# A change to a kernel

A Trainium2 kernel in raw Bass. Each change is traced through the code before it is run; then its result is given, and at the end why.

## The inputs

From the reference program:

~~~python
D_MODEL = 1024
BATCH = 1
SEQ = 1024
DEPTH = 2
GRID_W = 64
CTX_LEN = 256
HEAD_DIM = 64
A_HEADS = 8
A_KV_HEADS = 2
WINDOW = 128
A_BLOCK = 128
A_WIDTH = A_HEADS * HEAD_DIM
A_KV_WIDTH = A_KV_HEADS * HEAD_DIM
A_IN = A_WIDTH + 2 * A_KV_WIDTH
B_GROUPS = 8
B_WIDTH = 512
B_GROUP_DIM = B_WIDTH // B_GROUPS
CHUNK = 128
AB_IN = A_IN + 2 * B_WIDTH
AB_OUT = A_WIDTH + B_WIDTH
C_HEADS = 16
C_WIDTH = C_HEADS * HEAD_DIM
NA_ROWS = 8
NA_COLS = 16
NA_COL_BLOCK = 16
NA_KEY_COLS = 32
RPB_R = 2 * NA_ROWS - 1
RPB_C = 2 * NA_COLS - 1
D_FF = 4 * D_MODEL
ROPE_BASE = 10000.0
LN_EPS = 1e-5
NEG_INF = -1e30
DEEPNORM_ALPHA = (2 * DEPTH) ** 0.25
DEEPNORM_BETA = (8 * DEPTH) ** -0.25
N_EVEN = (DEPTH + 1) // 2
N_ODD = DEPTH // 2
kernel_name = 'hybrid_window_gmlp_natten_prefix_dit'
_drawn_inputs = setup_inputs
def setup_inputs(seed: int = 0) -> dict:
    key = jax.random.key(seed)
    ks = jax.random.split(key, 24)
    f32 = jnp.float32
    def nrm(k, shape, scale):
        return jax.random.normal(k, shape, f32) * scale
    return {
        'x': nrm(ks[0], (BATCH, SEQ, D_MODEL), 1.0),
        'c': nrm(ks[1], (BATCH, D_MODEL), 1.0),
        'ctx': nrm(ks[2], (BATCH, CTX_LEN, D_MODEL), 1.0),
        'c_ctx': nrm(ks[3], (D_MODEL,), 1.0),
        'w_mod': nrm(ks[4], (DEPTH, D_MODEL, 6 * D_MODEL), 0.5 * D_MODEL ** -0.5),
        'b_mod': nrm(ks[5], (DEPTH, 6 * D_MODEL), 0.02),
        'ab_w_in': nrm(ks[6], (N_EVEN, D_MODEL, AB_IN), D_MODEL ** -0.5),
        'a_sink': nrm(ks[7], (N_EVEN, A_HEADS), 1.0),
        'b_ln_g': 1.0 + nrm(ks[8], (N_EVEN, B_WIDTH), 0.02),
        'b_ln_b': nrm(ks[9], (N_EVEN, B_WIDTH), 0.02),
        'b_ws': nrm(ks[10], (N_EVEN, B_GROUPS, CHUNK, CHUNK), CHUNK ** -0.5),
        'b_bs': 1.0 + nrm(ks[11], (N_EVEN, B_GROUPS, CHUNK), 0.02),
        'ab_w_out': nrm(ks[12], (N_EVEN, AB_OUT, D_MODEL), DEEPNORM_BETA * AB_OUT ** -0.5),
        'c_w_in': nrm(ks[13], (N_ODD, D_MODEL, 3 * C_WIDTH), D_MODEL ** -0.5),
        'c_rpb': nrm(ks[14], (N_ODD, C_HEADS, RPB_R, RPB_C), 0.1),
        'c_w_out': nrm(ks[15], (N_ODD, C_WIDTH, D_MODEL), DEEPNORM_BETA * C_WIDTH ** -0.5),
        'ln1_g': 1.0 + nrm(ks[16], (DEPTH, D_MODEL), 0.02),
        'ln1_b': nrm(ks[17], (DEPTH, D_MODEL), 0.02),
        'mlp_w1': nrm(ks[18], (DEPTH, D_MODEL, D_FF), D_MODEL ** -0.5),
        'mlp_w2': nrm(ks[19], (DEPTH, D_FF, D_MODEL), DEEPNORM_BETA * D_FF ** -0.5),
        'ln2_g': 1.0 + nrm(ks[20], (DEPTH, D_MODEL), 0.02),
        'ln2_b': nrm(ks[21], (DEPTH, D_MODEL), 0.02),
    }
def setup_inputs(seed=0):
    import zlib
    import numpy as np
    out = dict(_drawn_inputs(seed))
    spreads = {}
    factors = {'ctx': 5.439,
     'b_mod': 3.33,
     'a_sink': 64.0,
     'b_ln_g': 61.98,
     'b_ln_b': 61.028,
     'b_bs': 62.104,
     'c_rpb': 64.0}
    for name, (base, spread) in spreads.items():
        noise = np.random.default_rng([zlib.crc32(name.encode()), seed]).standard_normal(out[name].shape)
        drawn = base * np.exp(spread * noise) if base else spread * noise
        out[name] = jnp.asarray(drawn.astype(out[name].dtype))
    for name, factor in factors.items():
        out[name] = (out[name] * factor).astype(out[name].dtype)
    return out
~~~

## The kernel

This version passes the check below. Parts that the changes do not touch are left out, as marked.

~~~python
import numpy as np
import concourse.bass as bass
from concourse import mybir
F32 = mybir.dt.float32
F32R = mybir.dt.float32r
ALU = mybir.AluOpType
ACT = mybir.ActivationFunctionType
AXX = mybir.AxisListType.X
P = 128
D = 1024
KT = D // P
SEQ, CTX = 1024, 256
# ... lines 13 to 22 left out
GRID_W, NA_ROWS, NA_COLS = 64, 8, 16
RPB_R, RPB_C = 2 * NA_ROWS - 1, 2 * NA_COLS - 1
GRID_R, BLK = SEQ // GRID_W, P // (SEQ // GRID_W)
# ... lines 26 to 68 left out
def stage_modulation(nc, io, k):
    sb = Place(nc, "mod")
# ... lines 71 to 76 left out
    s_silu, s_tr, s_col, s_mm, s_add, s_turn, s_mod = [k.sem(f"mod_{x}") for x in ("silu", "tr", "col", "mm", "add", "turn", "mod")]
# ... lines 78 to 136 left out
def mod_columns(k, batch, half, bank):
# ... lines 138 to 140 left out
    dst = k.mod[:, layer, at:at + 8, :].rearrange("p (q j) c -> p q j c", q=2)
# ... lines 142 to 144 left out
def stage_rows(nc, io, k, layer, kind):
# ... lines 146 to 179 left out
    s_dve, s_std, s_g, s_b, s_tr, s_mod, s_hh, s_hl = [sem(x) for x in ("dve", "std", "g", "b", "tr", "mod", "hh", "hl")]
# ... lines 181 to 197 left out
    with nc.Block() as block:
# ... lines 199 to 257 left out
        def _(act):
# ... lines 259 to 263 left out
            def modulate(t):
# ... lines 265 to 267 left out
                for j in range(KT):
                    col = lambda part: k.mod[:, next_layer, part * KT + j, cond(t):cond(t) + 1]
# ... lines 270 to 307 left out
        def _(dve):
# ... lines 309 to 315 left out
            def split_ht(t):
# ... lines 317 to 320 left out
                for (lo, src_of), (hi, _) in zip(placed(k.htl, t), placed(k.hth, t)):
                    a = dve.tensor_tensor(lo, src_of(modt[:, t % mbuf, :, :]), f32(hi), ALU.subtract)
# ... lines 323 to 416 left out
                            pe.wait_ge(s_low, t + 1)
                        for half in range(2):
                            n = slice(half * 512, half * 512 + 512)
                            o = k.bank[2 * (t % 2) + half][:, :]
                            pe.matmul(o, cath[:, t % 2, kt, :], wh[:, kt, n], start=kt == 0, stop=False)
                            pe.matmul(o, cath[:, t % 2, kt, :], wl[:, kt, n], start=False, stop=False)
                            i = pe.matmul(o, catl[:, t % 2, kt, :], wh[:, kt, n], start=False, stop=kt == KT - 1)
                    i.then_inc(s_yps, 1)
                if not last:
                    if kind == 1:
                        if t >= 1:
                            transposes(t - 1)
                    else:
                        transposes(t)
            if kind == 1:
                transposes(tiles - 1)
def stage_window(nc, io, k):
    tag = "a0"
    sb = Place(nc, tag, k.after_ht)
    G, S = 4, TOK // P
    N = G * S
    W = 3 * P + CTX
    RING = 5
    raw, wh, wl = {}, {}, {}
    raw["q"] = sb("rawq", [P, KT, P])
    wh["q"], wl["q"] = sb("wqh", [P, KT, P], F32R), sb("wql", [P, KT, P], F32R)
    qh, ql = sb("qh", [P, TOK], F32R), sb("ql", [P, TOK], F32R)
    kh, kl = sb("kh", [P, TOK], F32R), sb("kl", [P, TOK], F32R)
    v = sb("v", [P, S, P])
    ao = sb("ao", [P, 2, P])
    at_sx = sb.at
    sx = sb("sx", [P, 2, 2, 648])
    ptt = sb("ptt", [P, 2, 5, P])
    small = sb("small", [P, 2, 2, 4])
    rc, rs = sb("rc", [P, SEQ]), sb("rs", [P, SEQ])
    xq, t1, t2, rot = [sb(x, [P, 512]) for x in ("xq", "t1", "t2", "rot")]
    band, sink = sb("band", [P, 3 * P]), sb("sink", [P, 8])
    tabm, tabr = sb("tabm", [P, 2, 648]), sb("tabr", [P, 2, 520])
    at_ring = sb.at
    ring = [sb(f"ring{i}", [P, QUAD * PIECE]) for i in range(RING)]
    at_mrow = sb.at
    mrow, brow = sb("mrow", [P, PIECE]), sb("brow", [P, PIECE])
    head = Place(nc, "a0h", at_ring + 2 * QUAD * PIECE * 4)
    for x in "kv":
        raw[x], wh[x], wl[x] = head(f"raw{x}", [P, KT, P]), head(f"w{x}h", [P, KT, P], F32R), head(f"w{x}l", [P, KT, P], F32R)
    assert head.at <= at_mrow
    vt = nc.alloc_sbuf_tensor_at("a0h_vt", [P, TOK], F32, offset=at_sx)
    late = Place(nc, "a0g", at_ring)
    gwh, gwl = late("gwh", [P, 4, KT, P], F32R), late("gwl", [P, 4, KT, P], F32R)
    graw = late("graw", [P, 2, KT, P])
    assert late.at <= at_mrow
    gout = late("gout", [P, 2, 512])
    sem = lambda n: k.sem(f"a0_{n}")
    s_tab, s_skew, s_table, s_mid = sem("tab"), sem("skew"), sem("table"), sem("mid")
    s_raw = {x: sem(f"raw_{x}") for x in "kqv"}
    s_high, s_low = {x: sem(f"high_{x}") for x in "kqv"}, {x: sem(f"low_{x}") for x in "kqv"}
    s_proj, s_x, s_rot, s_hi, s_lo, s_vtr, s_v, s_zero = [sem(x) for x in ("proj", "x", "rot", "hi", "lo", "vtr", "v", "zero")]
    s_qk, s_max, s_exp, s_rec, s_p = [sem(x) for x in ("qk", "max", "exp", "rec", "p")]
    s_ta, s_tb, s_tc, s_pa, s_pb, s_pc, s_pv, s_o = [sem(x) for x in ("ta", "tb", "tc", "pa", "pb", "pc", "pv", "o")]
    s_st = [sem("st0"), sem("st1")]
    s_ring = [sem(f"ring{i}") for i in range(RING)]
    s_clear, s_brow, s_mm, s_add, s_turn, s_mod, s_gate = [sem(x) for x in ("clear", "brow", "mm", "add", "turn", "mod", "gate")]
    s_graw = [sem("graw0"), sem("graw1")]
    s_ghigh, s_glow, s_gproj, s_gout = [sem(x) for x in ("ghigh", "glow", "gproj", "gout")]
    s_gst = [sem("gst0"), sem("gst1")]
    token_groups = groups_of(TOK)
    SCORE_A, SCORE_B = k.pair[0], k.pair[1]
# ... lines 484 to 503 stand in the diff
    turned = lambda g: groups[g][0] != "v" and tokens(g)[0] < SEQ
    lows = [sum(x[0] != "v" for x in groups[:g]) for g in range(len(groups) + 1)]
    rots = [sum(turned(x) for x in range(g)) for g in range(len(groups) + 1)]
# ... lines 507 to 513 stand in the diff
        if t >= XT:
            return 512, [(512, SEQ, CTX)], [XT, XT + 1]
        if t == XT - 1:
            return 256, [(256, SEQ, CTX), (512, (t - 1) * P, 2 * P)], [XT, XT + 1, t - 1, t]
        if t == 0:
            return 256, [(256, 0, 2 * P), (512, SEQ, CTX)], [0, 1, XT, XT + 1]
        return 128, [(128, (t - 1) * P, 3 * P), (512, SEQ, CTX)], [t - 1, t, t + 1, XT, XT + 1]
    def table(hh, t):
        n = P * len(layout(t)[2]) + 1
        return tabr[:, hh, 0:n] if t == XT - 1 else tabm[:, hh, W + 1 - n:W + 1]
    fives = [sum(len(layout(unit(m)[1])[2]) > 4 for m in range(n)) for n in range(N + 1)]
    w_view = io["ab_w_in"][0].rearrange("(k p) n -> p k n", p=P)
    raw_count = lambda kind, it: (32 if kind == "q" else 16) * (it + 1)
    with nc.Block() as block:
        @block.sync
        def _(sp):
            def weights(kind, it):
                if it:
                    sp.wait_ge(s_low[kind], it)
                if kind == "q":
                    for hh in range(2):
                        col = it * HD + hh * 256
                        sp.dma_start(raw[kind][:, :, hh * HD:(hh + 1) * HD], w_view[:, :, col:col + HD]).then_inc(s_raw[kind], 16)
                else:
                    col = 512 + P * "kv".index(kind)
                    sp.dma_start(raw[kind][:, :, :], w_view[:, :, col:col + P]).then_inc(s_raw[kind], 16)
            def skew_column(c):
                src = bass.AP(tensor=k.rp_dram.tensor, offset=(GRID_R - 1) * RP_W + BLK - 1 - c,
                              ap=[[RP_W * RP_W, 16], [-RP_W, GRID_R], [1, GRID_R * RP_W]])
                sp.dma_start(k.skew_dram.rearrange("h (r c) i -> c h r i", c=BLK)[c], src).then_inc(s_skew, 16)
            def store(n):
                it, t = unit(n)
                sp.wait_ge(s_o, n + 1)
                sp.dma_start(k.cat_dram.rearrange("(a g d) t -> g a d t", a=4, g=4)[it, 0:2, :, t * P:(t + 1) * P],
                             ao[:, n % 2, :]).then_inc(s_st[n % 2], 16)
            def chunk(i):
                if i < 2:
                    pass
                elif i < RING:
                    sp.wait_ge(s_proj, 6)
                else:
                    sp.wait_ge(s_mm, i - RING + 1)
                sp.dma_start(ring[i % RING][:, :], mod_weights(io, i // KT + 1, i % KT)).then_inc(s_ring[i % RING], 16)
            def biases(b):
                if b == 1:
                    sp.wait_ge(s_clear, 1)
                else:
                    sp.wait_ge(s_add, b - 1)
                for q in range(QUAD):
                    sp.dma_start(brow[quad(q), :], mod_bias(io, b, q)).then_inc(s_brow, 16)
            def gate_store(b):
                sp.wait_ge(s_add, b)
                q0, g = gate_rows[b]
                for q in (q0, q0 + 1):
                    j = 4 * (q - q0)
                    sp.dma_start(k.gate_dram[g // 2, g % 2].rearrange("(j c) p -> c j p", c=2)[:, j:j + 4, :],
                                 mrow[quad(q), :].rearrange("c (j p) -> c j p", p=P)).then_inc(s_gate, 16)
            def gate_weights(u):
                if u < 2:
                    sp.wait_ge(s_mm, CHUNKS)
                else:
                    sp.wait_ge(s_glow, u - 1)
# ... lines 576 to 582 stand in the diff
            for kind in "kvq":
                weights(kind, 0)
            sp.dma_start(rc[:, :], io["rope_c"]).then_inc(s_tab, 16)
            sp.dma_start(rs[:, :], io["rope_s"]).then_inc(s_tab, 16)
            sp.dma_start(band[:, :], io["band"]).then_inc(s_tab, 16)
            sp.dma_start(sink[:, :], bass.AP(tensor=io["a_sink"].tensor, offset=0, ap=[[0, P], [1, 8]])).then_inc(s_tab, 16)
            for i in range(2):
                chunk(i)
            biases(1)
            weights("q", 1)
            for i in range(2, RING):
                chunk(i)
            for n in range(N + 1):
# ... lines 596 to 602 stand in the diff
                    if b < 5:
                        biases(b + 1)
                    else:
                        gate_weights(0)
                        gate_weights(1)
                if n in first:
                    beside(first[n])
                if n:
                    store(n - 1)
                if n in second:
                    beside(second[n])
                if n in q_splits and q_splits[n] + 1 < G:
                    weights("q", q_splits[n] + 1)
                for u in gate_splits.get(n, ()):
                    if u + 2 < 8:
                        gate_weights(u + 2)
                if n in skews:
                    skew_column(skews[n])
            sp.wait_ge(s_skew, 16 * BLK)
            for i in range(2):
                sp.wait_ge(s_st[i], 16 * (N // 2))
                sp.wait_ge(s_gst[i], 16 * S)
            sp.wait_ge(s_gate, 16 * 8)
        @block.gpsimd
        def _(pool):
            pool.memset(brow[:, :], 0.0).then_inc(s_clear, 1)
            for hh in range(2):
                pool.memset(tabm[:, hh, 3 * P:W], 0.0)
                i = pool.memset(tabr[:, hh, 0:CTX], 0.0)
            i.then_inc(s_table, 1)
            pool.wait_ge(s_tab, 64)
            for hh in range(2):
                pool.tensor_copy(tabm[:, hh, 0:3 * P], band[:, :])
                pool.tensor_copy(tabr[:, hh, CTX:CTX + 2 * P], band[:, 0:2 * P])
            for it in range(G):
                if it:
                    pool.wait_ge(s_max, 2 * S * it)
                for hh in range(2):
                    one = sink[:, 4 * hh + it:4 * hh + it + 1]
                    pool.tensor_copy(tabm[:, hh, W:W + 1], one)
                    i = pool.tensor_copy(tabr[:, hh, 2 * CTX:2 * CTX + 1], one)
                i.then_inc(s_mid, 1)
        @block.scalar
        def _(act):
            def split(kind, it):
                act.wait_ge(s_raw[kind], raw_count(kind, it))
                if it:
                    act.wait_ge(s_proj, kind_done[kind, it - 1])
                src, dst = raw[kind][:, :, :], wh[kind][:, :, :]
                if kind == "v":
                    act.activation(dst, src, ACT.Copy).then_inc(s_high[kind], 1)
                    return
                src = src.rearrange("p k (h i e) -> p (k h) e i", h=2, e=2)
                dst = dst.rearrange("p k (h e i) -> p (k h) e i", h=2, e=2)
                for e in range(2):
                    i = act.activation(dst[:, :, e, :], src[:, :, e, :], ACT.Copy)
                i.then_inc(s_high[kind], 1)
            def take(g):
                a, n = tokens(g)
                act.wait_ge(s_proj, g + 1)
                if rots[g]:
                    act.wait_ge(s_rot, 3 * rots[g] - 1)
                act.activation(xq[:, 0:n], bank_of(g)[:, 0:n], ACT.Copy).then_inc(s_x, 1)
            def high(g):
                kind, it, j = groups[g]
                a, n = tokens(g)
                x = bank_of(g)[:, 0:n]
                if turned(g):
                    act.wait_ge(s_rot, 3 * (rots[g] + 1))
                    x = rot[:, 0:n]
                else:
                    act.wait_ge(s_proj, g + 1)
                if kind == "v":
                    act.activation(vt[:, a:a + n], x, ACT.Copy).then_inc(s_hi, 1)
                elif kind == "k":
                    act.activation(kh[:, a:a + n], x, ACT.Copy).then_inc(s_hi, 1)
                else:
                    act.activation(qh[:, a:a + n], x, ACT.Copy, scale=HD ** -0.5).then_inc(s_hi, 1)
            def exps(n):
                keys = P * len(layout(unit(n)[1])[2]) + 1
                for hh in range(2):
                    act.wait_ge(s_max, 2 * n + hh + 1)
                    x, sm = sx[:, n % 2, hh, 0:keys], small[:, n % 2, hh, :]
                    act.activation(x, x, ACT.Exp, bias=sm[:, 0:1], scale=-1.0, accum_out=sm[:, 1:2]).then_inc(s_exp, 1)
            def evacuate(n):
                m = min(4, len(layout(unit(n)[1])[2]))
                act.wait_ge(s_ta, n + 1)
                if n:
                    act.wait_ge(s_pv, n)
                act.activation(ptt[:, 0, 0:m, :], TA[:, 0:m * P].rearrange("p (j q) -> p j q", q=P), ACT.Copy).then_inc(s_pa, 1)
            def out(n):
                act.wait_ge(s_pv, n + 1)
                if n >= 2:
# ... lines 696 to 702 stand in the diff
                    else:
                        high(i)
                elif kind == "gate":
                    act.wait_ge(s_gproj, i + 1)
                    if i == 0:
                        act.wait_ge(s_mod, 10)
                        act.wait_ge(s_gate, 16 * 8)
                    if i >= 2:
                        act.wait_ge(s_gst[i % 2], 16 * (i // 2))
                    act.activation(gout[:, i % 2, :], BESIDE[:, :], ACT.Copy).then_inc(s_gout, 1)
            for kind in "kvq":
                split(kind, 0)
            for g in range(HEAD):
                if turned(g):
                    take(g)
                high(g)
            for n in range(N + 1):
                late = n in first
                if n and not late:
                    evacuate(n - 1)
                if n < N:
                    exps(n)
                if n in parted_at:
                    high(parted_at[n])
                if n and late:
                    evacuate(n - 1)
                if n in first:
                    beside(first[n])
                if n:
                    out(n - 1)
                if n in second:
                    beside(second[n])
                if n in q_splits:
                    split("q", q_splits[n])
                for u in gate_splits.get(n, ()):
                    act.wait_ge(s_graw[u % 2], 16 * (u // 2 + 1))
                    if u >= 4:
                        act.wait_ge(s_gproj, S)
                    act.activation(gwh[:, u % 4, :, :], graw[:, u % 2, :, :], ACT.Copy).then_inc(s_ghigh, 1)
        @block.vector
        def _(dve):
            k.clear_last(dve)
            def split(kind, it):
                dve.wait_ge(s_high[kind], it + 1)
                src, dst, h = raw[kind][:, :, :], wl[kind][:, :, :], f32(wh[kind][:, :, :])
                if kind == "v":
                    dve.tensor_tensor(dst, src, h, ALU.subtract).then_inc(s_low[kind], 1)
                    return
                src = src.rearrange("p k (h i e) -> p (k h) e i", h=2, e=2)
                dst = dst.rearrange("p k (h e i) -> p (k h) e i", h=2, e=2)
                h = h.rearrange("p k (h e i) -> p (k h) e i", h=2, e=2)
                for e in range(2):
                    i = dve.tensor_tensor(dst[:, :, e, :], src[:, :, e, :], h[:, :, e, :], ALU.subtract)
                i.then_inc(s_low[kind], 1)
            def rotate(g):
                a, n = tokens(g)
                c = 3 * rots[g]
                dve.wait_ge(s_x, rots[g] + 1)
                if c:
                    last = max(x for x in range(g) if turned(x))
                    dve.wait_ge(s_hi, last + 1)
                    dve.wait_ge(s_lo, lows[last] + 1)
                dve.tensor_tensor(t1[:, 0:n], xq[:, 0:n], rc[:, a:a + n], ALU.mult).then_inc(s_rot, 1)
                for qd in range(4):
                    o, x = slice(32 * (qd ^ 1), 32 * (qd ^ 1) + 32), slice(32 * qd, 32 * qd + 32)
                    i = dve.tensor_tensor(t2[o, 0:n], xq[x, 0:n], rs[x, a:a + n], ALU.mult)
                i.then_inc(s_rot, 1)
                dve.wait_ge(s_rot, c + 2)
                dve.tensor_tensor(rot[:, 0:n], t1[:, 0:n], t2[:, 0:n], ALU.add).then_inc(s_rot, 1)
            def low(g):
# ... lines 773 to 775 left out
                if turned(g):
                    dve.wait_ge(s_rot, 3 * rots[g] + 3)
                    x = rot[:, 0:n]
                dve.wait_ge(s_hi, g + 1)
                if kind == "k":
                    dve.tensor_tensor(kl[:, a:a + n], x, f32(kh[:, a:a + n]), ALU.subtract).then_inc(s_lo, 1)
                else:
                    dve.scalar_tensor_tensor(out=ql[:, a:a + n], in0=x, scalar=HD ** -0.5, in1=f32(qh[:, a:a + n]),
                                             op0=ALU.mult, op1=ALU.subtract).then_inc(s_lo, 1)
            def values_in(j):
                a, n = token_groups[j]
                dve.wait_ge(s_vtr, j + 1)
                dve.tensor_copy(v[:, a // P:(a + n) // P, :], k.bank[4 + j][:, 0:n].rearrange("p (j q) -> p j q", q=P)).then_inc(s_v, 1)
            def maxima(n):
                it, t = unit(n)
                dve.wait_ge(s_qk, n + 1)
                if n >= 2:
                    dve.wait_ge(s_exp, 2 * n - 2)
                if n % S == 0:
                    dve.wait_ge(s_mid, it + 1)
                at, _, tiles = layout(t)
                keys = P * len(tiles) + 1
                for hh, two in enumerate((SCORE_A, SCORE_B)):
                    sm = small[:, n % 2, hh, :]
                    dve.tensor_tensor_reduce(sx[:, n % 2, hh, 0:keys], two[:, at:at + keys], table(hh, t), -1.0, 3.0e38,
                                             ALU.add, ALU.min, sm[:, 0:1]).then_inc(s_max, 1)
            def evacuate(n):
                count = len(layout(unit(n)[1])[2])
                m = min(4, count)
                dve.wait_ge(s_tb, n + 1)
                dve.tensor_copy(ptt[:, 1, 0:m, :], TB[:, 0:m * P].rearrange("p (j q) -> p j q", q=P)).then_inc(s_pb, 1)
                if count > 4:
                    dve.wait_ge(s_tc, fives[n] + 1)
                    dve.tensor_copy(ptt[:, :, 4, :], TC[:, 0:2 * P].rearrange("p (j q) -> p j q", q=P)).then_inc(s_pc, 1)
            def normalise(n):
                keys = P * len(layout(unit(n)[1])[2])
                for hh in range(2):
                    x, sm = sx[:, n % 2, hh, 0:keys], small[:, n % 2, hh, :]
                    dve.wait_ge(s_exp, 2 * n + hh + 1)
                    dve.reciprocal(sm[:, 2:3], sm[:, 1:2]).then_inc(s_rec, 1)
                    dve.wait_ge(s_rec, 2 * n + hh + 1)
                    dve.tensor_scalar(x, x, sm[:, 2:3], None, ALU.mult).then_inc(s_p, 1)
            def mod_rows(b):
                dve.wait_ge(s_mm, KT * b)
                dve.wait_ge(s_brow, 16 * QUAD * b)
                if b > 1:
                    dve.wait_ge(s_turn, b - 1)
                    dve.wait_ge(s_gate, 16 * 2 * sum(x < b for x in gate_rows))
                dve.tensor_tensor(mrow[0:ROWS4, :], BESIDE[0:ROWS4, :], brow[0:ROWS4, :], ALU.add).then_inc(s_add, 1)
            def mod_parts(b):
                dve.wait_ge(s_turn, b)
                for half in range(2):
                    dst, src, plus = mod_columns(k, b, half, BESIDE)
                    dve.tensor_scalar(dst, src, plus, None, ALU.add).then_inc(s_mod, 1)
            for kind in "kvq":
                split(kind, 0)
            dve.wait_ge(s_tab, 64)
            for g in range(HEAD):
                if turned(g):
                    rotate(g)
                if groups[g][0] != "v":
                    low(g)
            for j in range(3):
                values_in(j)
            dve.wait_ge(s_hi, HEAD)
            dve.memset(SCORE_A[:, 768:769], 0.0)
            dve.memset(SCORE_B[:, 768:769], 0.0).then_inc(s_zero, 1)
            dve.wait_ge(s_table, 1)
            for n in range(N + 1):
                late = n in first
                if n < N:
# ... lines 847 to 853 stand in the diff
                if not late and n < N:
                    normalise(n)
                if n in parted_at:
                    low(parted_at[n])
                if n in first and first[n][0] == "q" and not turned(first[n][1]):
                    low(first[n][1])
                if n in rotated_at:
                    rotate(rotated_at[n])
                if n in second and second[n][0] == "turn":
                    mod_parts(second[n][1])
                if n in q_splits:
                    split("q", q_splits[n])
                for u in gate_splits.get(n, ()):
                    dve.wait_ge(s_ghigh, u + 1)
                    dve.tensor_tensor(gwl[:, u % 4, :, :], graw[:, u % 2, :, :], f32(gwh[:, u % 4, :, :]), ALU.subtract).then_inc(s_glow, 1)
        @block.tensor
        def _(pe):
            def bank_free(g):
                before = [x for x in range(g) if x % 4 == g % 4]
                if before and groups[before[-1]][0] == "v":
                    pe.wait_ge(s_hi, before[-1] + 1)
                elif before and turned(before[-1]):
                    pe.wait_ge(s_x, rots[before[-1]] + 1)
                elif before:
                    pe.wait_ge(s_lo, lows[before[-1]] + 1)
# ... lines 879 to 885 stand in the diff
                    pe.wait_ge(s_lo, lows[i] + 1)
                elif kind == "mod":
                    pe.wait_ge(s_add, i)
                elif kind == "turn":
                    pe.wait_ge(s_mod, 2 * i)
                else:
                    pe.wait_ge(s_gout, i + 1)
            def job(g, begin, end):
                kind, it, j = groups[g]
                a, n = tokens(g)
                if begin == 0 and j == 0:
                    pe.wait_ge(s_low[kind], it + 1)
                o = bank_of(g)[:, 0:n]
                for kt in range(begin, end):
                    mv_h, mv_l = k.hth[:, kt, a:a + n], k.htl[:, kt, a:a + n]
                    pe.matmul(o, wh[kind][:, kt, :], mv_h, start=kt == 0, stop=False)
                    pe.matmul(o, wh[kind][:, kt, :], mv_l, start=False, stop=False)
                    i = pe.matmul(o, wl[kind][:, kt, :], mv_h, start=False, stop=kt == KT - 1)
                if end == KT:
                    i.then_inc(s_proj, 1)
            def gating(i, begin, end):
                ts = slice(i % S * P, (i % S + 1) * P)
                if begin == 0 and i % S == 0:
                    pe.wait_ge(s_glow, 4 * (i // S + 1))
                for kt in range(begin, end):
                    pe.matmul(BESIDE[:, :], k.hth[:, kt, ts], gwh[:, :, kt, :], start=kt == 0, stop=False)
                    pe.matmul(BESIDE[:, :], k.hth[:, kt, ts], gwl[:, :, kt, :], start=False, stop=False)
# ... lines 913 to 920 stand in the diff
                        x = pe.matmul(BESIDE[quad(q), :], k.ccol[:, kt:2 * KT:KT], ring[i % RING][:, q * PIECE:(q + 1) * PIECE],
                                      start=kt == 0, stop=kt == KT - 1)
                    x.then_inc(s_mm, 1)
            def turn_rows(b):
                for j in range(4):
                    x = pe.transpose(BESIDE[:, j * P:j * P + ROWS4], mrow[0:ROWS4, j * P:(j + 1) * P], k.ident[0:ROWS4, 0:ROWS4])
                x.then_inc(s_turn, 1)
            def turn_values(j):
                a, n = token_groups[j]
                pe.wait_ge(s_hi, 3 + j + 1)
                for i in range(n // P):
                    x = pe.transpose(k.bank[4 + j][:, i * P:(i + 1) * P], vt[:, a + i * P:a + (i + 1) * P], k.ident[:, :])
                x.then_inc(s_vtr, 1)
            def scores(n):
                it, t = unit(n)
                if n:
                    pe.wait_ge(s_max, 2 * n)
                qs = slice(t * P, (t + 1) * P)
                for col, key, m in layout(t)[1]:
                    for i, (a, b) in enumerate(((qh, kh), (qh, kl), (ql, kh))):
                        for hh, two in enumerate((SCORE_A, SCORE_B)):
                            rows_of = slice(hh * HD, (hh + 1) * HD)
                            x = pe.matmul(two[:, col:col + m], a[rows_of, qs], b[rows_of, key:key + m], start=i == 0, stop=i == 2)
                x.then_inc(s_qk, 1)
            def turn(n):
                count = len(layout(unit(n)[1])[2])
                for hh, (bank, s) in enumerate(((TA, s_ta), (TB, s_tb))):
                    pe.wait_ge(s_p, 2 * n + hh + 1)
                    if n:
                        if hh == 0:
                            pe.wait_ge(s_o, n)
                        else:
                            pe.wait_ge(s_pb, n)
                    for j in range(min(4, count)):
                        i = pe.transpose(bank[:, j * P:(j + 1) * P], sx[:, n % 2, hh, j * P:(j + 1) * P], k.ident[:, :])
                    i.then_inc(s, 1)
                if count > 4:
                    if fives[n]:
                        pe.wait_ge(s_pc, fives[n])
                    for hh in range(2):
                        i = pe.transpose(TC[:, hh * P:(hh + 1) * P], sx[:, n % 2, hh, 4 * P:5 * P], k.ident[:, :])
                    i.then_inc(s_tc, 1)
            def products(n):
                it, t = unit(n)
                tiles = layout(t)[2]
                pe.wait_ge(s_pa, n + 1)
                pe.wait_ge(s_pb, n + 1)
                if len(tiles) > 4:
                    pe.wait_ge(s_pc, fives[n] + 1)
                for j, kt in enumerate(tiles):
                    for hh in range(2):
                        ds = slice(hh * HD, (hh + 1) * HD)
                        i = pe.matmul(TA[ds, 0:P], v[:, kt, ds], ptt[:, hh, j, :], start=j == 0, stop=j == len(tiles) - 1)
                i.then_inc(s_pv, 1)
            for g in range(HEAD):
                bank_free(g)
                job(g, 0, KT)
            for j in range(3):
                turn_values(j)
            pe.wait_ge(s_zero, 1)
            pe.wait_ge(s_lo, lows[HEAD])
            pe.wait_ge(s_v, 3)
            before = None
            for n in range(N + 1):
                if n < N:
                    it, t = unit(n)
                    if it and t in (0, 4, 8):
                        pe.wait_ge(s_lo, lows[groups.index(("q", it, t // 4))] + 1)
# ... lines 989 to 1002 stand in the diff
                    job(f[1], KT - 2, KT)
                elif f and f[0] == "gate":
                    gating(f[1], KT - 2, KT)
                if n:
                    products(n - 1)
                f = second.get(n)
                if f:
                    beside_free(before)
                    before = f
                    if f[0] == "turn":
                        turn_rows(f[1])
                    else:
                        gating(f[1], 0, KT)
def stage_mix(nc, io, k):
    sb = Place(nc, "gate", k.after_ht)
    T = XT + CT
    gv, uu, vn = [sb(x, [P, T, 512]) for x in ("gv", "uu", "vn")]
    bo = sb("bo", [P, 2, 512])
    wsr, wst = sb("wsr", [P, 8, P]), sb("wst", [P, 8, P])
    bsr, bst = sb("bsr", [8, P]), sb("bst", [P, 8])
    lng, lnb = sb("lng", [P, 512]), sb("lnb", [P, 512])
    bot = sb("bot", [P, 2, 4, P])
    stats, mv, rstd = sb("stats", [P, 2, 6]), sb("mv", [P, T, 2]), sb("rstd", [P, 2, T])
    sem = lambda n: k.sem(f"gate_{n}")
    s_in, s_v, s_u = sem("in"), sem("v"), sem("u")
    s_wst, s_wsc, s_gelu, s_gelu_u, s_stat, s_std, s_dve, s_ln, s_mix, s_bo, s_bt, s_bc = [sem(x) for x in (
        "wst", "wsc", "gelu", "gelu_u", "stat", "std", "dve", "ln", "mix", "bo", "bt", "bc")]
    s_st = [sem("st0"), sem("st1")]
    s_vt, s_ut = [sem(f"v{t}") for t in range(T)], [sem(f"u{t}") for t in range(T)]
    B = 3
    with nc.Block() as block:
        @block.sync
        def _(sp):
            for t in range(T):
                sp.dma_start(gv[:, t, :], k.gpre_dram[0, t * P:(t + 1) * P, :]).then_inc(s_vt[t], 16)
                if t == 1:
                    sp.dma_start(wsr[:, :, :], io["b_ws"][0].rearrange("g p q -> p g q")).then_inc(s_in, 16)
                    sp.dma_start(bsr[:, :], io["b_bs"][0]).then_inc(s_in, 16)
                    sp.dma_start(lng[:, :], bass.AP(tensor=io["b_ln_g"].tensor, offset=0, ap=[[0, P], [1, 512]])).then_inc(s_in, 16)
                    sp.dma_start(lnb[:, :], bass.AP(tensor=io["b_ln_b"].tensor, offset=0, ap=[[0, P], [1, 512]])).then_inc(s_in, 16)
            for t in range(T):
                sp.dma_start(uu[:, t, :], k.gpre_dram[1, t * P:(t + 1) * P, :]).then_inc(s_ut[t], 16)
            for t in range(T):
                sp.wait_ge(s_bc, t + 1)
                sp.dma_start(k.cat_dram.rearrange("(j p) t -> p j t", p=P)[:, 4:8, t * P:(t + 1) * P], bot[:, t % 2, :, :]).then_inc(s_st[t % 2], 16)
            for i in range(2):
                sp.wait_ge(s_st[i], 16 * (T // 2))
        @block.scalar
        def _(act):
            for t in range(T):
                act.wait_ge(s_vt[t], 16)
                act.activation(gv[:, t, :], gv[:, t, :], ACT.Gelu).then_inc(s_gelu, 1)
            act.wait_ge(s_stat, 2 * T)
            act.activation(rstd[:, 0, :], mv[:, :, 1], ACT.Sqrt, bias=k.eps[:, 0:1]).then_inc(s_std, 1)
            for t in range(T):
                act.wait_ge(s_ut[t], 16)
                act.activation(uu[:, t, :], uu[:, t, :], ACT.Gelu).then_inc(s_gelu_u, 1)
            for t in range(T):
                act.wait_ge(s_bt, t + 1)
                if t >= 2:
                    act.wait_ge(s_st[t % 2], 16 * (t // 2))
                act.activation(bot[:, t % 2, :, :], k.bank[6 + t % 2][:, :].rearrange("p (j q) -> p j q", q=P), ACT.Copy).then_inc(s_bc, 1)
        @block.gpsimd
        def _(pool):
            pool.wait_ge(s_in, 64)
            for t in range(0, T, 2):
                x = vn[:, t, :]
                pool.wait_ge(s_dve, t // 2 * 3 + 2)
# ... lines 1071 to 1117 left out
        def _(pe):
# ... lines 1119 to 1132 left out
            def turn(t):
# ... lines 1134 to 1139 left out
            for m in range(T // 2 + 1):
                if m < T // 2:
                    mix(m)
                if m:
                    turn(2 * m - 2)
                    turn(2 * m - 1)
def stage_attention(nc, io, k):
# ... lines 1147 to 1173 left out
    s_proj, s_hi, s_lo, s_vtr, s_v = [sem(x) for x in ("proj", "hi", "lo", "vtr", "v")]
# ... lines 1175 to 1180 left out
    for kind in KINDS:
        for j, (a, n) in enumerate(qgroups if kind == "q" else kgroups):
            groups.append((kind, 0, j, a, n))
    HEAD = len(groups)
# ... lines 1185 to 1187 left out
        for slot, kind, j in todo:
# ... lines 1189 to 1195 left out
    kind_done = {(kind, it): max((g + 1 for g, x in enumerate(groups) if x[0] == kind and x[1] == it), default=0)
# ... lines 1197 to 1218 left out
    with nc.Block() as block:
# ... lines 1220 to 1331 left out
        def _(dve):
# ... lines 1333 to 1351 left out
            def maxima(n):
# ... lines 1353 to 1362 left out
                for hh, two in enumerate((SCORE_A, SCORE_B)):
# ... lines 1364 to 1387 left out
            for i, g in enumerate(values):
# ... lines 1389 to 1406 left out
        def _(pe):
            def bank_free(g):
                before = [x for x in range(g) if bank_of(x) is bank_of(g)]
                if g < HEAD:
                    before = [x for x in range(g) if x % 4 == g % 4]
                else:
                    before = [x for x in range(HEAD, g)]
                if not before:
                    return
                x = before[-1]
# ... lines 1417 to 1420 left out
            def job(g, first, last):
                kind, it, j, a, n = groups[g]
                if first == 0:
# ... lines 1424 to 1427 left out
                for kt in range(first, last):
# ... lines 1429 to 1440 left out
            def scores(n):
# ... lines 1442 to 1445 left out
                for col, key, m in layout(t)[1]:
                    for i, (a, b) in enumerate(((qh, kh), (qh, kl), (ql, kh))):
                        for hh, two in enumerate((SCORE_A, SCORE_B)):
# ... lines 1449 to 1452 left out
            def turn(n):
                count = len(layout(unit(n)[1])[2])
                for hh, (bank, s) in enumerate(((TA, s_ta), (TB, s_tb))):
# ... lines 1456 to 1470 left out
            def products(n):
# ... lines 1472 to 1477 left out
                for j, kt in enumerate(tiles):
# ... lines 1479 to 1484 left out
            for i, g in enumerate(g for g in range(HEAD) if groups[g][0] == "v"):
# ... lines 1486 to 1488 left out
            for n in range(N + 1):
# ... lines 1490 to 1501 left out
                if n:
                    if n in turn_step:
                        pe.wait_ge(s_v, values_before[turn_step[n]] + 1)
                    turn(n - 1)
# ... lines 1506 to 1509 left out
def stage_mlp(nc, io, k, layer):
# ... lines 1511 to 1541 left out
    with nc.Block() as block:
# ... lines 1543 to 1566 left out
        def _(act):
            def step(c):
# ... lines 1569 to 1572 left out
                for g, (a, n) in enumerate(groups):
# ... lines 1574 to 1589 left out
        def _(pool):
            def step(c):
# ... lines 1592 to 1594 left out
                for g, (a, n) in enumerate(groups):
# ... lines 1596 to 1607 left out
        def _(dve):
# ... lines 1609 to 1625 left out
            def step(c):
                for g, (a, n) in enumerate(groups):
# ... lines 1628 to 1648 left out
        def _(pe):
            def second(c, g):
# ... lines 1651 to 1663 left out
            def step(c):
                for g, (a, n) in enumerate(groups):
                    if not (isinstance(c, int) and c == 0):
                        second(c - 1, g)
# ... lines 1668 to 1679 left out
            for g in range(NG):
                second(NCH - 1, g)
def constants():
# ... lines 1683 to 1696 left out
    first = np.clip(r - NA_ROWS // 2, 0, GRID_R - NA_ROWS)
    out["rowm"] = np.where((kr >= first) & (kr < first + NA_ROWS), 0, NEG).astype(np.float32)
# ... lines 1699 to 1702 left out
def build(nc, io, out):
# ... lines 1704 to 1707 left out
    for name, shape in (("ident", [P, P]), ("eps", [P, 1]), ("mod", [P, 2, 48, 2]), ("ccol", [P, 2 * KT])):
# ... lines 1709 to 1711 left out
    k.ident, k.eps, k.mod, k.ccol = (small[x] for x in ("ident", "eps", "mod", "ccol"))
# ... lines 1713 to 1737 left out
def kernel(**inputs):
# ... lines 1739 to 1745 left out
    for name, a in constants().items():
# ... lines 1747 to 1752 left out
~~~

## The check

Each version is built for the chip and then run in the instruction-level simulator with its race detector on. The run must end, and the outputs must be finite and agree with the reference within bounds. A version can fail by a data race, a semaphore race, a deadlock, NaN or inf, wrong values, a read of memory that it has not written, or a refusal by the build. The simulator fills memory that was never written with NaN and refuses most reads of bytes that still belong to an earlier tile.

## Change 1, to the kernel above

~~~diff
--- before.py
+++ after.py
@@ -484,20 +484,23 @@
     TA, TB, TC, BESIDE = k.bank[4], k.bank[5], k.bank[6], k.bank[7]
     groups = [(kind, 0, j) for kind in "kvq" for j in range(3)]
     HEAD = len(groups)
-    q_slot = {(1, 0): 5, (1, 1): 9, (1, 2): 12, (2, 0): 15, (2, 1): 19, (2, 2): 22, (3, 0): 25, (3, 1): 29, (3, 2): 31}
+    q_slot = {(1, 0): 3, (1, 1): 7, (1, 2): 11, (2, 0): 15, (2, 1): 19, (2, 2): 20, (3, 0): 25, (3, 1): 31, (3, 2): 32}
     first, second = {}, {}
     for (it, j), n in q_slot.items():
         first[n] = ("q", len(groups))
         groups.append(("q", it, j))
-    for b, n in ((1, 2), (2, 7), (3, 11), (4, 14), (5, 17)):
-        first[n], second[n] = ("mod", b), ("turn", b)
-    gates = [20, 21, -22, 23, 24, -25, 26, 27, 28, 30] + [32, 33, 34, 35, -35, 36, 37, -37, 38, 39]
+    parts = ((0, 3), (3, 6), (6, KT))
+    for b in range(1, 6):
+        for i, (lo, hi) in enumerate(parts):
+            first[4 * (b - 1) + i] = ("mod", b, lo, hi)
+        second[4 * (b - 1) + 2] = ("turn", b)
+    gates = [21, 22, 23, 24, -25, 26, 27, 28, 29, 30] + [33, 34, -34, 35, 36, -36, 37, 38, -38, 39]
     for i, n in enumerate(gates):
         (second if n < 0 else first)[abs(n)] = ("gate", i)
-    q_splits = {1: 1, 13: 2, 23: 3}
-    gate_splits = {18: (0, 1), 19: (2, 3), 31: (4, 5, 6, 7)}
+    q_splits = {1: 1, 12: 2, 21: 3}
+    gate_splits = {19: (0, 1), 20: (2, 3), 30: (4, 5), 31: (6, 7)}
     skews = {21 + 2 * c: c for c in range(BLK)}
-    chunk_slot = lambda i: {1: 2, 2: 7, 3: 11, 4: 14, 5: 17}[i // KT + 1]
+    chunk_slot = lambda i: 4 * (i // KT) + i % KT // 3
     CHUNKS = 5 * KT
     gate_rows = {1: (0, 0), 2: (2, 1), 4: (0, 2), 5: (2, 3)}
     tokens = lambda g: token_groups[groups[g][2]]
@@ -507,7 +510,7 @@
     kind_done = {(kind, it): max((g + 1 for g, x in enumerate(groups) if x[0] == kind and x[1] == it), default=0)
                  for kind in "kqv" for it in range(G)}
     bank_of = lambda g: k.bank[g % 4] if g < HEAD else BESIDE
-    rotated_at = {n + 1: g for n, (x, g) in ((n, f) for n, f in first.items() if f[0] == "q") if turned(g)}
+    rotated_at = {n + 1: f[1] for n, f in first.items() if f[0] == "q" and turned(f[1])}
     parted_at = {n + 1: g for n, g in rotated_at.items()}
     unit = lambda n: (n // S, n % S)
     def layout(t):
@@ -576,7 +579,7 @@
                 col = 768 + (512 if u < 4 else 0) + P * (u % 4)
                 sp.dma_start(graw[:, u % 2, :, :], w_view[:, :, col:col + P]).then_inc(s_graw[u % 2], 16)
             def beside(f):
-                kind, i = f
+                kind, i = f[0], f[1]
                 if kind == "gate":
                     sp.wait_ge(s_gout, i + 1)
                     sp.dma_start(k.gpre_dram[i // S, i % S * P:(i % S + 1) * P, :], gout[:, i % 2, :]).then_inc(s_gst[i % 2], 16)
@@ -596,7 +599,7 @@
                 for i in range(RING, CHUNKS):
                     if chunk_slot(i - RING) == n:
                         chunk(i)
-                if n in first and first[n][0] == "mod":
+                if n in first and first[n][0] == "mod" and first[n][3] == KT:
                     b = first[n][1]
                     if b in gate_rows:
                         gate_store(b)
@@ -696,7 +699,7 @@
                     act.wait_ge(s_st[n % 2], 16 * (n // 2))
                 act.activation(ao[:, n % 2, :], TA[:, 0:P], ACT.Copy).then_inc(s_o, 1)
             def beside(f):
-                kind, i = f
+                kind, i = f[0], f[1]
                 if kind == "q":
                     if turned(i):
                         take(i)
@@ -847,7 +850,7 @@
                     maxima(n)
                 if late and n < N:
                     normalise(n)
-                if n in first and first[n][0] == "mod":
+                if n in first and first[n][0] == "mod" and first[n][3] == KT:
                     mod_rows(first[n][1])
                 if n:
                     evacuate(n - 1)
@@ -879,7 +882,7 @@
             def beside_free(f):
                 if f is None:
                     return
-                kind, i = f
+                kind, i = f[0], f[1]
                 if kind == "q" and turned(i):
                     pe.wait_ge(s_x, rots[i] + 1)
                 elif kind == "q":
@@ -913,8 +916,8 @@
                     x = pe.matmul(BESIDE[:, :], k.htl[:, kt, ts], gwh[:, :, kt, :], start=False, stop=kt == KT - 1)
                 if end == KT:
                     x.then_inc(s_gproj, 1)
-            def modulation(b):
-                for kt in range(KT):
+            def modulation(b, begin, end):
+                for kt in range(begin, end):
                     i = KT * (b - 1) + kt
                     pe.wait_ge(s_ring[i % RING], 16 * (i // RING + 1))
                     for q in range(QUAD):
@@ -989,14 +992,15 @@
                     scores(n)
                 f = first.get(n)
                 if f:
-                    beside_free(before)
+                    if f[0] != "mod" or f[2] == 0:
+                        beside_free(before)
                     before = f
                     if f[0] == "q":
                         job(f[1], 0, KT - 2)
                     elif f[0] == "gate":
                         gating(f[1], 0, KT - 2)
                     else:
-                        modulation(f[1])
+                        modulation(*f[1:])
                 if n:
                     turn(n - 1)
                 if f and f[0] == "q":
~~~

### Trace

1. The diff, hunk by hunk:
 - `q_slot` moves the side q jobs. Modulation batches become three parts each in `first`, with turns in `second`. `gates`, `q_splits`, `gate_splits` and `chunk_slot` get new trips. These touch BESIDE (bank 7), the ring, brow/mrow, gwh/gwl, and s_mm, s_proj, s_hi, s_lo, s_rot.
 - `rotated_at` is rewritten for longer tuples.
 - SP `beside` unpacks `f[0], f[1]`.
 - SP runs its bias/gate branch only when `first[n][3] == KT`.
 - ACT `beside` unpacks the same way.
 - DVE calls `mod_rows` only on the last part.
 - `beside_free` unpacks the same way.
 - `modulation` gets a begin and an end.
 - PE skips `beside_free` for parts that do not begin at 0, and calls `modulation(*f[1:])`.

2. Constants. TOK is 1280, so S = 10 and N = 40. HEAD = 9. Side groups in insertion order are g9 (1,0) at trip 3, g10 (1,1) at 7, g11 (1,2) at 11, g12 (2,0) at 15, g13 (2,1) at 19, g14 (2,2) at 20, g15 (3,0) at 25, g16 (3,1) at 31 and g17 (3,2) at 32. The PE lines use `t // 4` for the q part and `t in (0, 4, 8)`, so the token groups start at 0, 512 and 1024. Only j = 0 and 1 are turned, since j = 2 starts at SEQ.

3. Do slots collide? Modulation fills 0-2, 4-6, 8-10, 12-14 and 16-18, with turns at 2, 6, 10, 14 and 18. Gates in `first` take 21-24, 26-30 and 33-39; in `second` they take 25, 34, 36 and 38. That gives 10 + 10 gates and no key taken twice. Trip 25 holds q in `first` and gate 4 in `second`, which is in order.

4. Modulation split over trips: is the BESIDE accumulation broken between parts? Batch 1 runs kt 0-2 at trip 0, 3-5 at trip 1 and 6-7 at trip 2. `start=kt == 0` fires once. No job or gate uses BESIDE at trips 0 or 1, and `turn_rows(1)` at trip 2 comes after `beside_free(("mod", 1, ...))`, which waits s_add >= 1. At trip 0 `before` is None, but head projections use banks 0-3 and values use 4-6, so bank 7 is unused. The partial sum survives.

5. Ring supply: could PE starve? `chunk_slot` gives chunks 0-2 trip 0, 3-5 trip 1, 6-7 trip 2, 8 trip 4. SP issues chunks 5-7 at trip 0 after s_mm >= 1, 2, 3, which are exactly what PE reaches at trip 0. Chunks 8-10 follow at trip 1 (s_mm 4-6), 11-12 at trip 2 (s_mm 7, 8), and 13 at trip 4. Part 2 of batch 1 needs chunks 3-5, all issued by trip 0. The last, chunk 39, reuses the slot of chunk 34 (trip 16). The supply stays ahead.

6. Bias and gate rows: `biases(2)` at trip 2 waits s_add >= 1, raised by `mod_rows(1)` at trip 2 after s_mm >= 8. For batch 2, `mod_rows` waits s_turn >= 1 and s_gate >= 32, and SP stored gate row set 1 at trip 2. DVE runs `mod_rows` before `evacuate(n - 1)`, while PE issues the third part before `turn(n - 1)`, so the two do not cross.

7. q weights. `split("q", 1)` at trip 1 precedes job g9 at trip 3. `split("q", 2)` at 12 waits s_proj >= 12, reached by g11 at trip 11. `split("q", 3)` at 21 waits s_proj >= 15, reached if g14 finishes at 20. The gate weights start at trip 18 behind s_mm >= 40 and overwrite ring storage only after that.

8. Order of the high parts. `rotated_at` puts rotation one trip after the job and `parted_at` two trips after. For g9: take at 3, rotate at 4, high and low at 5. For g10: 7, 8, 9. For g11, not turned: high and low at 11. For g12: 15, 16, 17. For g13: take at 19, rotate at 20, high at 21. For g14, not turned: high in ACT `beside` at 20. So g14's high is issued before g13's. Does a count depend on group order?

9. It does. DVE `low` contains `dve.wait_ge(s_hi, g + 1)`. s_hi rises once per `high`. After the head it is 9, and g9-g12 bring it to 13 by trip 17. At trip 20 ACT runs `high(14)`: it takes the else branch `act.wait_ge(s_proj, g + 1)` with 15. g13's job finished in trip 19 and g14's finishes in trip 20, so this passes, and s_hi becomes 14.

10. DVE at trip 20. `first[20]` is ("q", 14) and not turned, so the line `low(first[n][1])` runs `low(14)`, waiting s_hi >= 15. The value is 14. The missing increment is `high(13)` in ACT.

11. Can ACT reach and pass `high(13)`? It sits at trip 21 under `if n in parted_at`, after `exps(21)`. `exps(21)` waits s_max >= 43, raised by DVE `maxima(21)`, which is in DVE's trip 21, behind `low(14)`. Independently, `high(13)` waits `s_rot >= 3 * (rots[13] + 1)`, whose last increments come from `rotate(13)`. In the DVE loop `if n in rotated_at: rotate(...)` stands after the `low(first[n][1])` line at the same trip 20. Both prerequisites are behind the stuck wait on DVE's own in-order queue.

12. Could another increment of s_hi rescue it? The printed increments are in `high` alone, and ACT has no further `high` between 20 and 21. ACT stops at `exps(21)`. PE then stops too: `scores(22)` needs s_max, which no longer rises. SP waits for stores that never come. The cycle is DVE low(14) -> ACT high(13) -> DVE rotate(13)/maxima(21) -> DVE low(14).

13. Did the old layout avoid it? Old slots had (2,1) at 19 and (2,2) at 22, so high at 21 preceded high at 22. (3,1) at 29 had its high at 31; ACT executes the `parted_at` line before `beside(first[31])`, so order held with a gap of two. The new gap of one at 19/20 breaks it. The same gap appears at 31/32, where g17's high at 32 would precede g16's at 33.

14. Is anything faulty met earlier than trip 20? BESIDE handovers are guarded: q to mod at trip 4 waits s_x for g9's take, turn to q at trip 3 waits s_mod >= 2, q g11 to mod at 12 waits s_lo, and turn at 18 to q at 19 waits s_mod >= 10. g13 to g14 at 20 waits s_x for the take. The rotate buffers for g10 wait s_hi >= 10 and s_lo of g9, both given at trip 5. Nothing races in those trips.

15. Weighing: the modulation split itself is sound. The wait in `low(14)` is unsatisfiable on every schedule, because it depends only on per-engine program order and counts. The forecast is a hang in the window stage at trip 20, before any output exists to compare.

Verdict before the run: it deadlocks (chance of passing: 3 in 100).

### Result

The version deadlocked.

~~~text
DeadlockException: Deadlock detected!
simulate(): machine quiescent with 15 timeline(s) still parked — deadlock:
  Core 0: DVE waits for ACT, ACT waits for DVE.
  The program has branches, so an instruction said to be still to come may never run.
  Core 0: DVE is stuck at I-1905 (TensorScalarPtr, kernel.py:786): a0_hi (Sem163) is 14 and must be >= 15. ACT I-1117 (Activation, kernel.py:683) would add 1, but comes 2 instructions after I-1113, where ACT is stuck; 3 more instructions would add to it.
  Core 0: ACT is stuck at I-1113 (Activation, kernel.py:689): a
~~~

## Trying a fix

Steps 8 to 13 found it: DVE's a0_hi, 14 against 15, is `low(14)` before `high(13)`; ACT's line is cut. An unturned job needs two trips after its predecessor, so (2, 2) and (3, 2) move to 21 and 33; gates 0 and 10 become second there.

~~~diff
--- before.py
+++ after.py
@@ -485,5 +485,5 @@
     groups = [(kind, 0, j) for kind in "kvq" for j in range(3)]
     HEAD = len(groups)
-    q_slot = {(1, 0): 3, (1, 1): 7, (1, 2): 11, (2, 0): 15, (2, 1): 19, (2, 2): 20, (3, 0): 25, (3, 1): 31, (3, 2): 32}
+    q_slot = {(1, 0): 3, (1, 1): 7, (1, 2): 11, (2, 0): 15, (2, 1): 19, (2, 2): 21, (3, 0): 25, (3, 1): 31, (3, 2): 33}
     first, second = {}, {}
     for (it, j), n in q_slot.items():
@@ -495,5 +495,5 @@
             first[4 * (b - 1) + i] = ("mod", b, lo, hi)
         second[4 * (b - 1) + 2] = ("turn", b)
-    gates = [21, 22, 23, 24, -25, 26, 27, 28, 29, 30] + [33, 34, -34, 35, 36, -36, 37, 38, -38, 39]
+    gates = [-21, 22, 23, 24, -25, 26, 27, 28, 29, 30] + [-33, 34, -34, 35, 36, -36, 37, 38, -38, 39]
     for i, n in enumerate(gates):
         (second if n < 0 else first)[abs(n)] = ("gate", i)
~~~

At trips 21 and 33 `parted_at` now runs the turned part before the unturned one on both ACT and DVE, so s_hi and s_lo rise in group order. Gates 0 and 10 follow `products` there, with s_glow at 4 and 8 already. Trips 20 and 32 become non-late, consistently on both engines. The split `q` at 21 still follows job 14. A hidden fault in the split modulation is the remaining risk. Chance of passing: 88 in 100.

The patched version passed the check.

The pass confirms that the new slots remove the hang and that the split modulation holds its result; the patched version was not run on a chip. The patch cures the fault at both pairs of trips. No run tested the move of (3, 2) from 32 to 33 alone. The patch leaves `BESIDE` without a job at trips 20 and 32, and gates 0 and 10 no longer start before `turn(n - 1)`.

## Why change 1 failed

A counter holds how many jobs are done, not which ones, so `dve.wait_ge(s_hi, g + 1)` is right only while the high parts come in index order. A turned job's comes two trips after its slot, an unturned job's in its own. The old gaps of three and two trips kept that order. A chip would hang too: the cycle is in the code, and the Trainium skill on debugging hangs lists unsatisfiable semaphore waits as a cause.

The trace in hindsight. Steps 9 to 11 decided it. Step 12 is false in "`scores(22)` needs s_max": PE stops earlier, in trip 21. There `scores(21)` passes with `s_max` at 42, then `beside_free(("q", 14))` waits for `s_lo` >= 12 (`lows[14]` is 11), while `s_lo` stands at 10. Its "SP waits for stores that never come" is also inexact: `store(19)` can go, since ACT passes `out(19)` in trip 20, and SP then stops in the same trip at `gate_weights(4)`, which waits for `s_glow` >= 3 while DVE has raised it only to 2. The cycle named is unaffected. The second fault of step 13, trips 31 and 32, was never reached; the patched version lacks it, since `high(16)` precedes `high(17)` within trip 33. The split modulation of step 15 ends at trip 18, before the hang, but the failing version had no outputs to compare; the patched version keeps that split and passes. The deciding steps use the token groups, and the lines that define `TOK` and `groups_of` are left out; step 2 takes the starts from printed lines, and the message agrees with them.

To carry over. When jobs move between trips and a wait on a shared counter uses a job's index, list the trip and in-trip place of every increment. Check for each wait that the increments up to its count include that job's own and that none of them depends on the wait passing, especially where some jobs finish trips later than others.
